# A change to a kernel

A Trainium2 kernel in raw Bass. Each change is traced through the code before it is run; then its result is given, and at the end why.

## The inputs

From the reference program:

~~~python
D_MODEL = 1024
BATCH = 1
SEQ = 512
DEPTH = 1
CONV_CH = D_MODEL
CONV_K = 31
HEAD_DIM = 128
N_HEADS = D_MODEL // HEAD_DIM
DELTA_W = N_HEADS * HEAD_DIM
SHORT_CONV = 5
N_DIR = 2
CHUNK = 64
D_FF = -(-8 * D_MODEL // (3 * 256)) * 256
PLE_DIM = 256
NORM_EPS = 1e-6
LN_EPS = 1e-5
IN_SIZES = (CONV_CH, CONV_CH, DELTA_W, DELTA_W, DELTA_W, DELTA_W,
            N_DIR * N_HEADS, N_DIR * N_HEADS, D_MODEL, D_MODEL)
IN_TOTAL = sum(IN_SIZES)
POOL_WINDOWS = (2, 4, 8, 16)
POOL_WIDTH = D_MODEL // 2
POOL_GROUP = POOL_WIDTH // len(POOL_WINDOWS)
HEAD_DIM_2 = 64
N_HEADS_2 = (D_MODEL // 2) // HEAD_DIM_2
N_KV_HEADS = 2
ATTN_WIDTH = N_HEADS_2 * HEAD_DIM_2
KV_WIDTH = N_KV_HEADS * HEAD_DIM_2
WINDOW = 128
BLOCK = 128
ROPE_THETA = 500000.0
ROT_DIM = HEAD_DIM_2 // 4
MIX_WIDTH = POOL_WIDTH + ATTN_WIDTH
IN_WIDTH = POOL_WIDTH + ATTN_WIDTH + 2 * KV_WIDTH
D_FF_2 = 2816
EPS = 1e-6
NEG_INF = -1e30
_drawn_inputs = setup_inputs
def setup_inputs(seed=0):
    out = dict(first_inputs(seed))
    for name, value in second_inputs(seed + 1).items():
        if name != "x":
            out[name + "_2"] = value
    return out
def setup_inputs(seed=0):
    import zlib
    import numpy as np
    out = dict(_drawn_inputs(seed))
    spreads = {}
    factors = {'conv_dw_b': 5.456,
     'conv_ln_b': 8.0,
     'delta_norm_g': 3.019,
     'g_pl': 5.85,
     'sinks_2': 5.755,
     'ffn2_post_2': 3.535}
    for name, (base, spread) in spreads.items():
        noise = np.random.default_rng([zlib.crc32(name.encode()), seed]).standard_normal(out[name].shape)
        drawn = base * np.exp(spread * noise) if base else spread * noise
        out[name] = __import__('jax').numpy.asarray(drawn.astype(out[name].dtype))
    for name, factor in factors.items():
        out[name] = (out[name] * factor).astype(out[name].dtype)
    return out
~~~

## The kernel

This version passes the check below. Parts that the changes do not touch are left out, as marked.

~~~python
import numpy as np
import concourse.bass as bass
from concourse import mybir
from contextlib import ExitStack
F32 = mybir.dt.float32
F32R = mybir.dt.float32r
ALU = mybir.AluOpType
ACT = mybir.ActivationFunctionType
P = 128
T = 512
D = 1024
KT = D // P
FT = 2816 // P
KH = FT // 2
H = 8
HH = 4
NC = T // P
CK = 31
CP = CK // 2
SK = 5
SP_ = SK // 2
W64 = 64
LEVELS = 6
PT_ = 4
HD2 = 64
NB = T // P
ROT = HD2 // 4
THETA = 500000.0
POOL_W = (2, 4, 8, 16)
NEG = -1e30
EPS = 1e-6
LN_EPS = 1e-5
VEC = ["g_mix", "conv_b", "ln_g", "ln_b", "g_ffn", "g_pl", "g_plp", "g_final",
       "ffn1_pre", "ffn1_post", "mix_pre", "mix_post", "ffn2_pre", "ffn2_post"]
NV = len(VEC) + CK
C_ID, C_ONE, C_TRI, C_LVL, C_I64 = 0, P, 2 * P, 4 * P, 4 * P + 2 * LEVELS * W64
C_END = C_I64 + W64
# ... lines 38 to 45 left out
    for lv in range(LEVELS):
# ... lines 47 to 55 left out
def mixer_table():
    perm = np.zeros((P, P), np.float32)
    for h in range(0, P, HD2):
        for d in range(ROT // 2):
            perm[h + d + ROT // 2, h + d] = -1.0
            perm[h + d, h + d + ROT // 2] = 1.0
    q, k = np.arange(P)[:, None], np.arange(2 * P)[None, :]
    band = np.where((k > q) & (k <= q + P), 0.0, NEG)
    t = np.arange(16)
    edge = np.concatenate([1.0 / np.minimum(t + 1, w) for w in POOL_W])
    return np.concatenate([perm, band, np.broadcast_to(edge, (P, 64))], 1).astype(np.float32)
class Units:
    def __init__(self):
        self.src, self.cols, self.at = [], [], {}
    def add(self, name, src, cols):
        self.at[name] = len(self.src)
        self.src.append(src)
        self.cols.append(cols)
class Outs:
    def __init__(self):
        self.reader, self.at = [], {}
    def add(self, name, reader):
        self.at[name] = len(self.reader)
        self.reader.append(reader)
    def count(self, o):
        return self.reader[:o + 1].count(self.reader[o])
def build(nc, a, out):
    ctx = ExitStack()
    with ctx:
        sems = {}
        def S(name):
            if name not in sems:
                sems[name] = ctx.enter_context(nc.semaphore(name))
            return sems[name]
        ALL = 212832
        base = [nc.sbuf_base + (-nc.sbuf_base) % 32]
        first = base[0]
        def at(name, cols, dtype=F32, offset=None, shape=None):
            if offset is None:
                offset = base[0]
                base[0] += cols * 4 + (-cols * 4) % 32
            assert offset + cols * 4 <= first + ALL, (name, offset + cols * 4 - first - ALL)
            return nc.alloc_sbuf_tensor_at(name, shape or [P, cols], dtype, offset=offset)
        UC = KH * P
# ... lines 100 to 102 left out
        A_OFF = base[0]
        a_hi = at("a_hi", KT * T, F32R, shape=[P, KT, T])
        a_lo = at("a_lo", KT * T, F32R, shape=[P, KT, T])
        X_OFF = base[0]
# ... lines 107 to 117 left out
        R_OFF = base[0]
# ... lines 119 to 121 left out
        id64 = consts[:, C_I64:C_I64 + W64]
        def v(name, t):
            return vec[:, t, VEC.index(name):VEC.index(name) + 1]
        base[0] = R_OFF
        PAD = T + 2 * CP
# ... lines 127 to 133 left out
        gat = at("gat", 6 * 64, shape=[P, 6, NC, 16])
        D_OFF = base[0]
        J = 2 * HH
        en = at("en", J * P, shape=[P, J, P])
        et = at("et", J * P, shape=[P, J, P])
        lc = at("lc", J * W64, shape=[P, J, W64])
        ls = at("ls", 2 * J * W64, shape=[P, 2, J, W64])
        tb = at("tb", J * W64, shape=[P, J, W64])
        ub = at("ub", J * W64, shape=[P, J, W64])
# ... lines 143 to 147 left out
        qd = at("qd", J * P, shape=[P, J, P])
# ... lines 149 to 169 left out
        PW = 16
# ... lines 171 to 174 left out
        Q_OFF = base[0]
# ... lines 176 to 190 left out
        pg = ctx.enter_context(nc.psum_tensor("pg", [P, 2, T], F32))
        pA = ctx.enter_context(nc.psum_tensor("pA", [P, J, P], F32))
        pB = ctx.enter_context(nc.psum_tensor("pB", [P, J, P], F32))
        pC = ctx.enter_context(nc.psum_tensor("pC", [P, J, P], F32))
        c0 = pC[:, 0:HH, :].rearrange("p (j a) b -> p (j a b)", a=1).rearrange("p (j c) -> p j c", c=W64)
        c1 = pC[:, HH:J, :].rearrange("p (j a) b -> p (j a b)", a=1).rearrange("p (j c) -> p j c", c=W64)
        spill_g = nc.dram_tensor("spill_g", [16, P, T], F32, kind="Internal").ap()
        spill_z = nc.dram_tensor("spill_z", [H, P, T], F32, kind="Internal").ap()
        spill_p = nc.dram_tensor("spill_p", [KT, P, T], F32, kind="Internal").ap()
        U = Units()
# ... lines 201 to 206 left out
        def qkv_units(half):
            for h in range(HH * half, HH * half + HH):
                for i in range(3):
                    U.add(("qkv", 3 * h + i), a["w_in"][(2 + i) * KT + h], KT * P)
# ... lines 211 to 219 left out
        def ffn_units(f):
            for m in range(FT):
                U.add(("fg" + f, m), a["w_gu" + f][m], KT * P)
                U.add(("fu" + f, m), a["w_gu" + f][FT + m], KT * P)
            for m in range(KT):
                for i in range(2):
                    U.add(("fd" + f, 2 * m + i), a["w_dn" + f][m, i], KH * P)
        MIX = [("mk", 0), ("mv", 0), ("mq", 0), ("mq", 1), ("mq", 2), ("mu", 3), ("mq", 3),
               ("mu", 2), ("mu", 1), ("mu", 0)]
        MFILL = MIX[5:]
        COL = {"mu": 0, "mq": 4, "mk": 8, "mv": 9}
# ... lines 231 to 234 left out
        for key in MIX:
# ... lines 236 to 239 left out
        N_UNITS = len(U.src)
        O = Outs()
        AUX = {}
        def aux(key, reader):
            O.add(key, reader)
            AUX[key] = len(AUX)
# ... lines 246 to 287 left out
        def ffn_outs(f, nu):
            for m in range(FT):
                O.add(("fg" + f, m), "D")
                if m == 0:
                    aux(("n", nu), "A")
                O.add(("fu" + f, m), "D")
            for m in range(KT):
                O.add(("fd" + f, m), "D" if f == "0" else "A")
# ... lines 296 to 303 left out
        MAUX = {2: [("rp", 3)], 8: [("rp", 4), ("yp", 3)], 11: [("yp", 2)], 14: [("yp", 1)]}
# ... lines 305 to 314 left out
        for i, key in enumerate(MFILL):
            O.add(key, "D")
            for k in MAUX.get(3 * i + 2, []):
                aux(k, "D" if k[0] == "rp" else "A")
        aux(("yp", 0), "A")
        aux(("n", 8), "A")
        aux(("n", 9), "A")
        for i in range(KT):
            O.add(("mo", i), "A")
        aux(("n", 10), "A")
        ffn_outs("2", 11)
        aux(("n", 12), "A")
        NORMS = [KT] * 8 + [PT_] * 2 + [KT] * 3
        SQ = [sum(NORMS[:i]) for i in range(len(NORMS))]
        AD = [sum(NORMS[:i]) - i for i in range(len(NORMS))]
        TAPS = [(2 * pr + i, j) for pr in range(KT // 2) for j in range(CK) for i in range(2)]
        taps_unit = 12
        A_, B_ = 3, 4
        GAP = [20, 10, 4] + [A_, B_] * (LEVELS - 1) + [5, 4, 4, 4, 10]
        TAP = [0, 4, 0] + [0, 5] * (LEVELS - 1) + [0, 2, 5, 5, 4]
        UNIT = 3 * KT
        assert sum(GAP) == 4 * UNIT and taps_unit * (KT - 2) + 4 * sum(TAP) >= len(TAPS)
        def cslot(t):
            return cacc[:, t, :] if t < 2 else cpad[:, t - 2, 0:T]
        def wait(eng, name, value):
            if not isinstance(value, int) or value > 0:
                eng.wait_ge(S(name), value)
        def ev_wait(eng, key):
            o = O.at[key]
            eng.wait_ge(S("ev" + O.reader[o]), O.count(o))
        def unit_out(eng, key, n=None):
            eng.wait_ge(S("gemm"), (U.at[key] if n is None else n) + 1)
        def aux_out(eng, key):
            eng.wait_ge(S("aux"), AUX[key] + 1)
        def bank(key):
            return pg[:, O.at[key] % 2, :]
        def quad(ap, n=HH):
            return ap.rearrange("p (n c) -> p n c", n=n)
        pa2 = pA[:, :, :].rearrange("p (b h k) c -> p b h (k c)", b=2, h=2)
        pb2 = pB[:, :, :].rearrange("p (b h k) c -> p b h k c", b=2, h=2)
        pc2 = pC[:, :, :].rearrange("p (b k) c -> p b (k c)", b=2)
        def chunk(d, r):
            return r if d == 0 else NC - 1 - r
        def filler(R):
            name, i = (("gate", 4 * R) if R < 4 else ("z", 4 * (R - 4)) if R < 6 else ("co", 4 * (R - 6)))
            return [(name, i + f) for f in range(4)]
        def parts(R, g):
            q, end = sum(GAP[:g]), sum(GAP[:g + 1])
            while q < end:
                f = q // UNIT
                e = min(end, (f + 1) * UNIT)
                yield filler(R)[f], q - f * UNIT, e - f * UNIT
                q = e
        def filled(R, g):
            return [key for key, q, e in parts(R, g) if e == UNIT]
        tmps = (tmp1, tmp2)
        SETS = ["h", "conv", "o", "ffn0", "pg", "ffn1", "mix", "out", "ffn2"]
        def set_count(s, t):
            return SETS.index(s) * KT + t + 1
# ... lines 374 to 376 left out
            def load(n, src=None, i=0):
                if not (isinstance(i, int) and n < 4):
                    sp.wait_ge(S("w_lo"), n - 3 + 4 * i)
                sp.dma_start(w_raw[:, n % 4, 0:U.cols[n]], U.src[n] if src is None else src)\
                    .then_inc(S(f"w_in{n % 4}"), 16)
            def side(t, src, ready):
                sp.wait_ge(S(ready[0]), ready[1])
                sp.dma_start(tmps[t % 2][:], src).then_inc(S(f"side{t % 2}"), 16)
            def ev(key):
                return ("ev" + O.reader[O.at[key]], O.count(O.at[key]))
# ... lines 387 to 438 left out
        def _(pe):
            def begin(key):
                o = O.at[key]
                if o >= 2:
                    q = o - 2
                    pe.wait_ge(S("ev" + O.reader[q]), O.count(q))
                return pg[:, o % 2, :]
            def products(n, act, k_n, dst, w_of, part=None, first=True, last=True, ready=None):
                hi, lo = act
                todo = [(k, w, b) for k in range(k_n) for w, b in ((w_hi, hi), (w_hi, lo), (w_lo, hi))]
                for q in range(*(part or (0, len(todo)))):
                    k, w, b = todo[q]
                    if ready and q % 3 == 0:
                        pe.wait_ge(S(ready[0]), ready[1] + k)
                    ins = pe.matmul(dst, w_of(w, n % 2, k), b(k), start=first and q == 0,
                                    stop=last and q == len(todo) - 1)
                return ins
            def fresh(s):
                return ("a_lo", set_count(s, 0))
            def w_tile(w, slot, k):
                return w[:, slot, k * P:(k + 1) * P]
            def act_a(k0=0):
                return (lambda k: a_hi[:, k0 + k, :]), (lambda k: a_lo[:, k0 + k, :])
            def unit(key, act=None, part=None, ready=None):
                n = U.at[key]
                if part is None or part[0] == 0:
                    pe.wait_ge(S("w_lo"), n + 1)
                    begin(key)
                ins = products(n, act or act_a(), KT, bank(key), w_tile, part, ready=ready)
                if part is None or part[1] == UNIT:
                    ins.then_inc(S("gemm"), 1)
            def column_sums(key, src, lhs=ones):
                pe.matmul(begin(key), lhs, src, start=True, stop=True).then_inc(S("aux"), 1)
# ... lines 472 to 501 left out
            for d in range(2):
                pe.matmul(quad(dst[:, 0:64], NC)[:, :, d * 8:d * 8 + 8], tri[d], gat[:, 0, :, d * 8:d * 8 + 8],
                          start=True, stop=True)
            pe.matmul(quad(dst[:, 64:128], NC), ones, gat[:, 0], start=True, stop=True).then_inc(S("aux"), 1)
            def qkv(half):
                for hh in range(HH + 1):
# ... lines 508 to 517 left out
                    if hh:
# ... lines 519 to 528 left out
                        ins.then_inc(S("aux"), 1)
            def gap(R, g):
                for key, q, e in parts(R, g):
                    unit(key, part=(q, e))
            halves = (slice(0, W64), slice(W64, P))
            def small(dst, lhs, rhs):
                for j in range(J):
                    for s in halves:
                        ins = pe.matmul(dst[s, j, :], lhs[s, j, :], rhs[s, j, :] if rhs is not None else id64[s, :],
                                        start=True, stop=True)
                return ins
            def delta(R):
                half, r = divmod(R, NC)
                prob = [(j, j // HH, j % HH, chunk(j // HH, r)) for j in range(J)]
                wait(pe, "g_all", 1)
                wait(pe, "o_acc", R)
                for j, d, hh, c in prob:
                    g_col = gat[:, 0, c, d * 8 + HH * half + hh:d * 8 + HH * half + hh + 1]
                    ins = pe.matmul(pA[:, j, :], g_col.to_broadcast([P, P]), tri[d], start=True, stop=True)
                ins.then_inc(S("grow"), 1)
                for j, d, hh, c in prob:
                    tok = slice(c * P, (c + 1) * P)
                    ins = pe.matmul(pB[:, j, :], kT[:, hh, tok], kT[:, hh, tok], start=True, stop=True)
                ins.then_inc(S("gram"), 1)
                gap(R, 0)
                pe.wait_ge(S("eg"), R + 1)
                for j, d, hh, c in prob:
                    tok = slice(c * P, (c + 1) * P)
                    ins = pe.matmul(pA[:, j, :], kT[:, hh, tok], qT[:, hh, tok], start=True, stop=True)
                ins.then_inc(S("kq"), 1)
                gap(R, 1)
                for lv in range(LEVELS):
                    pe.wait_ge(S("ls"), LEVELS * R + lv + 1)
                    if lv == 0:
                        wait(pe, "s_upd", (NC - 1) * half + r)
                        small(c0, ls[:, 0], None).then_inc(S("y"), 1)
                        gap(R, 2)
                        continue
                    pe.wait_ge(S("t_upd"), LEVELS * R + lv)
                    small(c0, ls[:, lv % 2], ub).then_inc(S("y"), 1)
                    gap(R, 2 * lv + 1)
                    pe.wait_ge(S("ycp"), LEVELS * R + lv)
                    small(c1, tb, yb).then_inc(S("uy"), 1)
                    small(c0, yb, tb).then_inc(S("yt"), 1)
                    gap(R, 2 * lv + 2)
                pe.wait_ge(S("t_upd"), LEVELS * (R + 1))
                lo, hi = halves
                for j in range(J):
                    s, b = (hi, lo) if j < HH else (lo, hi)
                    ins = pe.matmul(c0[b, j, :], en[s, j, b], en[s, j, s], start=True, stop=True)
                ins.then_inc(S("yf"), 1)
                gap(R, 13)
                pe.wait_ge(S("ycp"), LEVELS * (R + 1))
                for j in range(J):
                    b = lo if j < HH else hi
                    ins = pe.matmul(c1[b, j, :], tb[b, j, :], yb[b, j, :], start=True, stop=True)
                ins.then_inc(S("u12"), 1)
                gap(R, 14)
                pe.wait_ge(S("u12s"), R + 1)
                pe.wait_ge(S("kb"), R + 1)
# ... lines 589 to 636 left out
            def norm(nu, key=None):
                pe.wait_ge(S("add"), AD[nu] + KT - 1)
                column_sums(("n", nu), acc[:])
            def ffn(f, nu, s):
                def step(i):
                    for j in range(4):
# ... lines 643 to 651 left out
                        products(U.at[(nm, j // 2)], act_a(), KT, dst, w_tile,
                                 ready=fresh(s) if isinstance(i, int) and j == 0 else None).then_inc(S("gemm"), 1)
                        if isinstance(i, int) and i == 0 and j == 0:
                            norm(nu)
# ... lines 656 to 674 left out
            def rotate(i):
                if i == 0:
                    pe.wait_ge(S("in_c2"), 16)
                ev_wait(pe, ("mq", i - 1) if i else ("mk", 0))
                column_sums(("rp", i), zq[:, i], perm)
            def pooled(g):
                pe.wait_ge(S("wd"), PT_ - g)
                column_sums(("yp", g), wd[:, g], wpool[:, g])
# ... lines 683 to 697 left out
            def scores(s):
                i, n = divmod(s, NB)
                pe.wait_ge(S("qk2"), i + 2)
                wait(pe, "smask", s - 1)
                k0 = 1 if n == 0 else 0
                pe.matmul(pa2[:, s % 2, :, k0 * P:2 * P], qk2[:, i, n * P:(n + 1) * P],
                          kz[:, :, (n - 1 + k0) * P:(n + 1) * P], start=True, stop=True).then_inc(S("scores"), 1)
            def turn(s):
                k0 = 1 if s % NB == 0 else 0
                pe.wait_ge(S("prob"), s + 1)
                wait(pe, "ptcp", s - 1)
                for h in range(2):
                    for kb_ in range(k0, 2):
                        ins = pe.transpose(pb2[:, s % 2, h, kb_, :], sm[:, s % 3, h, kb_ * P:(kb_ + 1) * P], ident)
                ins.then_inc(S("turn"), 1)
# ... lines 713 to 738 left out
            def norm4(nu):
                pe.wait_ge(S("add"), AD[nu] + PT_ - 1)
                column_sums(("n", nu), acc[:])
# ... lines 742 to 749 left out
        def _(act):
            def hi(n, i=0, cols=None):
                act.wait_ge(S(f"w_in{n % 4}"), 16 * (n // 4 + 1) + 16 * i)
                if not (isinstance(i, int) and n < 2):
                    act.wait_ge(S("gemm"), n - 1 + 4 * i)
                c = U.cols[n] if cols is None else cols
                act.activation(w_hi[:, n % 2, 0:c], w_raw[:, n % 4, 0:c], ACT.Copy).then_inc(S("w_hi"), 1)
            def after(key):
                n = U.at[key]
                unit_out(act, key)
                if n + 2 < N_UNITS:
                    hi(n + 2)
            def square(nu, t, src):
                if t == 0:
                    wait(act, "recip", nu)
                    dst = acc[:]
                else:
                    wait(act, "add", AD[nu] + t - 2 if t > 2 else 0)
                    dst = sq[:, t % 2, :]
                act.activation(dst, src, ACT.Square).then_inc(S("sq"), 1)
            def root(nu):
                aux_out(act, ("n", nu))
                act.activation(acc[:], bank(("n", nu)), ACT.Sqrt, scale=1.0 / (P * NORMS[nu]), bias=eps_t[:, 0:1])\
                    .then_inc(S("evA"), 1)
            def high_o(h):
                act.wait_ge(S("on_z"), h + 1)
                act.activation(a_hi[:, h], oT[:, h], ACT.Copy).then_inc(S("a_hi"), 1)
            def root_o(h):
                aux_out(act, ("on", h))
                if h >= 2:
                    act.wait_ge(S("on_g"), h - 1)
                act.activation((acc, rstd)[h % 2][:], bank(("on", h)), ACT.Sqrt, scale=1.0 / P,
                               bias=eps_t[:, 0:1]).then_inc(S("evA"), 1)
# ... lines 783 to 811 left out
            act.wait_ge(S("in_g"), 16)
            act.activation(gat[:, 5, 0, :], gate_p[:, 0:16], ACT.Exp).then_inc(S("gA"), 1)
            act.wait_ge(S("gD"), 1)
            act.activation(gat[:, 2], gat[:, 3], ACT.Exp).then_inc(S("gA"), 1)
            act.wait_ge(S("gA"), 2)
            act.activation(gat[:, 4], gat[:, 2], ACT.Ln, bias=1.0).then_inc(S("gA"), 1)
            ev_wait(act, ("ab",))
            act.activation(gat[:, 1], gat[:, 1], ACT.Sigmoid).then_inc(S("gA"), 1)
            aux_out(act, ("gc",))
            b = bank(("gc",))
            act.activation(gat[:, 2], quad(b[:, 0:64], NC), ACT.Copy).then_inc(S("gA"), 1)
            act.activation(gat[:, 4], quad(b[:, 64:128], NC), ACT.Copy).then_inc(S("evA"), 1)
            act.wait_ge(S("gA"), 5)
            act.activation(gat[:, 3], gat[:, 2], ACT.Exp).then_inc(S("gA"), 1)
            ev_wait(act, ("gc",))
            act.activation(gat[:, 5], gat[:, 4], ACT.Exp).then_inc(S("gA"), 1)
            act.wait_ge(S("gD"), 3)
            act.activation(gat[:, 4], gat[:, 4], ACT.Exp).then_inc(S("g_all"), 1)
            def qkv(half):
                def padded(h, i):
                    key = ("qkv", 3 * h + i)
                    after(key)
                    if h == 0 and i == 0:
                        act.wait_ge(S("a_lo"), KT)
                        act.wait_ge(S("spp"), 16)
                    wait(act, "stap", SK * (3 * (h - 1) + i + 1))
                    act.activation(pad[:, i, SP_:SP_ + T], bank(key), ACT.Copy).then_inc(S("evA"), 1)
                def silu(h, i):
                    act.wait_ge(S("stap"), SK * (3 * h + i + 1))
                    y = sacc[:, h % 2, i]
                    act.activation(y, y, ACT.Silu).then_inc(S("silu"), 1)
                    if i < 2:
                        act.wait_ge(S("silu"), 3 * h + i + 1)
                        if h:
                            aux_out(act, ("l2", h - 1, i))
                        act.activation(sq[:, i, :], y, ACT.Square).then_inc(S("l2sq"), 1)
                for hh in range(HH + 1):
# ... lines 849 to 854 left out
                    if hh:
                        silu(h - 1, 2)
                        for i, s in enumerate((float(P), 1.0)):
                            aux_out(act, ("l2", h - 1, i))
                            wait(act, "qk_fin", 2 * (h - 2) + i + 1)
                            act.activation(l2r[:, i, :], bank(("l2", h - 1, i)), ACT.Sqrt, scale=s,
                                           bias=eps_t[:, 1 + i:2 + i]).then_inc(S("evA"), 1)
                    if hh < HH:
# ... lines 863 to 866 left out
                    if hh:
                        if half and hh == 1:
                            act.wait_ge(S("bv"), 4)
                            act.wait_ge(S("kb"), 4)
# ... lines 871 to 875 left out
            spilled = [0]
            def gap(R, g):
                for key in filled(R, g):
                    after(key)
                    if key[0] == "co":
                        continue
                    k = spilled[0]
                    spilled[0] += 1
                    if k >= 2:
                        act.wait_ge(S(f"spill{k % 2}"), 16 * (k // 2))
                    else:
                        ev_wait(act, ("gla", 6 + k))
                    func, dst = (ACT.Sigmoid, spill_g[key[1]]) if key[0] == "gate" else (ACT.Silu, spill_z[key[1]])
                    act.activation(tmps[k % 2][:], bank(key), func).then_inc(S("evA"), 1)
                    ev_wait(act, key)
                    act.dma_start(dst, tmps[k % 2][:]).then_inc(S(f"spill{k % 2}"), 16)
            lo, hi_ = slice(0, W64), slice(W64, P)
            def delta(R):
                half, r = divmod(R, NC)
                act.wait_ge(S("pre"), 2 * R + 1)
                act.activation(en[:], en[:], ACT.Exp, scale=-1.0).then_inc(S("en"), 1)
                act.wait_ge(S("pre"), 2 * R + 2)
                act.activation(et[:], et[:], ACT.Exp).then_inc(S("et"), 1)
                wait(act, "o", R)
                act.activation(qd[:], pA[:], ACT.Exp).then_inc(S("eg"), 1)
                act.wait_ge(S("L"), R + 1)
                wait(act, "ls", LEVELS * R)
                act.activation(lc[lo], en[lo, :, lo], ACT.Copy)
                act.activation(lc[hi_], en[hi_, :, hi_], ACT.Copy).then_inc(S("lc"), 1)
                for g in range(3):
                    gap(R, g)
                for lv in range(1, LEVELS):
                    act.wait_ge(S("y"), LEVELS * R + lv + 1)
                    act.activation(yb[:], c0, ACT.Copy).then_inc(S("ycp"), 1)
                    gap(R, 2 * lv + 1)
                    gap(R, 2 * lv + 2)
                act.wait_ge(S("yf"), R + 1)
                act.activation(yb[lo, 0:HH], c0[lo, 0:HH], ACT.Copy)
                act.activation(yb[hi_, HH:J], c0[hi_, HH:J], ACT.Copy).then_inc(S("ycp"), 1)
                gap(R, 13)
                gap(R, 14)
                act.wait_ge(S("wt"), R + 1)
                act.activation(kb[:, 0:HH], pA[:, 0:HH], ACT.Copy, scale=-1.0)
                act.activation(kb[:, HH:J], pA[:, HH:J], ACT.Copy, scale=-1.0).then_inc(S("wtcp"), 1)
                gap(R, 15)
                act.wait_ge(S("vn"), R + 1)
                act.activation(bv[:, 0:HH], pB[:, 0:HH], ACT.Copy)
                act.activation(bv[:, HH:J], pB[:, HH:J], ACT.Copy).then_inc(S("vcp"), 1)
                gap(R, 16)
                gap(R, 17)
            qkv(0)
            for R in range(4):
                delta(R)
            qkv(1)
            aux_out(act, ("mean",))
            act.activation(acc[:], bank(("mean",)), ACT.Copy, scale=1.0 / D).then_inc(S("evA"), 1)
            for t in range(KT):
                act.wait_ge(S("xc"), t + 1)
                if t > 2:
                    act.wait_ge(S("cva"), t - 2)
                act.activation(rstd[:] if t == 0 else sq[:, t % 2, :], cslot(t), ACT.Square).then_inc(S("cvs"), 1)
            delta(4)
            aux_out(act, ("var",))
            act.activation(acc[:], bank(("var",)), ACT.Sqrt, scale=1.0 / D, bias=eps_t[:, 3:4]).then_inc(S("evA"), 1)
            delta(5)
            for t in range(KT):
                act.wait_ge(S("xn"), t + 1)
                act.activation(cslot(t), cslot(t), ACT.Silu, scale=v("ln_g", t), bias=v("ln_b", t))\
                    .then_inc(S("ca"), 1)
            for t in range(KT):
# ... lines 946 to 965 left out
            def xset(s, t, g, nu):
                act.activation(a_hi[:, t], x[:, t], ACT.Copy, scale=v(g, t)).then_inc(S("a_hi"), 1)
                square(nu, t, x[:, t])
            for t in range(KT):
# ... lines 970 to 1006 left out
            def rope_tables():
                act.wait_ge(S("rope"), 1)
                act.activation(rsin[:], rcos[:], ACT.Sin).then_inc(S("rsin"), 1)
                act.wait_ge(S("rsin"), 1)
                act.activation(rcos[:], rpos[:].bitcast(F32), ACT.Sin, scale=-1.0, bias=gate_p[:, 58:59])\
                    .then_inc(S("rsin"), 1)
# ... lines 1013 to 1026 left out
            def post(nu, k, s, g, nu2):
                root(nu)
                if s:
                    for t in range(KT):
                        act.wait_ge(S("xu"), KT * k + t + 1)
                        xset(s, t, g, nu2)
# ... lines 1033 to 1041 left out
            def prob(s):
                k0 = P if s % NB == 0 else 0
                act.wait_ge(S("bias"), s + 1)
                for h in range(2):
                    y = sm[:, s % 3, h, k0:]
                    act.activation(y, y, ACT.Exp, scale=HD2 ** -0.5, bias=sml[:, 1, s, h:h + 1],
                                   accum_out=sml[:, 2, s, h:h + 1])
                act.activation(sml[:, 3, s], sml[:, 3, s], ACT.Exp).then_inc(S("exp"), 1)
            def pt_copy(s):
                k0 = 1 if s % NB == 0 else 0
                act.wait_ge(S("turn"), s + 1)
                wait(act, "values", s - 1)
                act.activation(ptb[:, s % 2, :, k0:], pb2[:, s % 2, :, k0:], ACT.Copy).then_inc(S("ptcp"), 1)
            def pooled(g):
                aux_out(act, ("yp", g))
                act.activation(mo[:, g], bank(("yp", g)), ACT.Copy, scale=gate_p[:, 46 + g:47 + g])\
                    .then_inc(S("evA"), 1)
                ev_wait(act, ("yp", g))
                square(8, PT_ - 1 - g, mo[:, g])
# ... lines 1061 to 1091 left out
        def _(dve):
            def lo(n, i=0, cols=None):
                dve.wait_ge(S("w_hi"), n + 1 + 4 * i)
                c = U.cols[n] if cols is None else cols
                dve.tensor_tensor(w_lo[:, n % 2, 0:c], w_raw[:, n % 4, 0:c],
                                  w_hi[:, n % 2, 0:c].bitcast(F32), ALU.subtract).then_inc(S("w_lo"), 1)
            def after(key):
                if U.at[key] + 2 < N_UNITS:
                    lo(U.at[key] + 2)
            def recip(nu):
                ev_wait(dve, ("n", nu))
                dve.reciprocal(rstd[:], acc[:]).then_inc(S("recip"), 1)
                dve.wait_ge(S("recip"), nu + 1)
            def low(s, t, src, scale=None):
                dve.wait_ge(S("a_hi"), set_count(s, t))
                if scale is None:
                    ins = dve.tensor_tensor(a_lo[:, t], src, a_hi[:, t].bitcast(F32), ALU.subtract)
                else:
                    ins = dve.scalar_tensor_tensor(a_lo[:, t], src, scale, a_hi[:, t].bitcast(F32),
                                                   ALU.mult, ALU.subtract)
                ins.then_inc(S("a_lo"), 1)
# ... lines 1113 to 1128 left out
            dve.wait_ge(S("p_hi"), 1)
            dve.tensor_tensor(p_lo[:], praw[:], p_hi[:].bitcast(F32), ALU.subtract).then_inc(S("p_lo"), 1)
            lo(0)
            lo(1)
# ... lines 1133 to 1167 left out
            dt = gate_p[:, 16:32].unsqueeze(1).to_broadcast([P, NC, 16])
            dve.tensor_tensor(gat[:, 2], ab[:, :, 0:16], dt, ALU.add).then_inc(S("gd"), 1)
            dve.tensor_copy(gat[:, 1], ab[:, :, 16:32]).then_inc(S("evD"), 1)
            dve.wait_ge(S("gd"), 1)
            dve.scalar_tensor_tensor(gat[:, 3], gat[:, 2], -1.0, gat[:, 2], ALU.mult, ALU.min).then_inc(S("gd"), 1)
            dve.wait_ge(S("gd"), 2)
            dve.tensor_scalar(gat[:, 0], gat[:, 2], 0.0, None, ALU.max).then_inc(S("gD"), 1)
            dve.wait_ge(S("gD"), 1)
            dve.wait_ge(S("gA"), 3)
            dve.tensor_tensor(gat[:, 0], gat[:, 0], gat[:, 4], ALU.add).then_inc(S("gD"), 1)
            dve.wait_ge(S("gD"), 2)
            ea = gat[:, 5, 0, :].unsqueeze(1).to_broadcast([P, NC, 16])
            dve.scalar_tensor_tensor(gat[:, 0], gat[:, 0], -1.0, ea, ALU.mult, ALU.mult).then_inc(S("g_raw"), 1)
            dve.wait_ge(S("gA"), 7)
            dve.tensor_tensor(gat[:, 4], gat[:, 4], gat[:, 2], ALU.subtract).then_inc(S("gD"), 1)
            dve.tensor_tensor(gat[:, 3], gat[:, 3], gat[:, 1], ALU.mult).then_inc(S("g_k"), 1)
            def qkv(half):
                def short_taps(h, i):
                    n = 3 * h + i
                    ev_wait(dve, ("qkv", n))
                    if h == 0 and i == 0:
                        dve.wait_ge(S("in_s"), 16)
                        dve.wait_ge(S("pzero"), 1)
                    y = sacc[:, h % 2, i]
                    if i < 2:
                        wait(dve, "qk_fin", 2 * (h - 2) + i + 1)
                    else:
                        if h >= 2:
                            dve.wait_ge(S("aux"), AUX[("tr", h - 2, 1)] + 1)
                    for j in range(SK):
                        src, w = pad[:, i, j:j + T], swt[:, i * H + h, j:j + 1]
                        if j == 0:
                            ins = dve.tensor_scalar(y, src, w, None, ALU.mult)
                        else:
                            dve.wait_ge(S("stap"), SK * n + j)
                            ins = dve.scalar_tensor_tensor(y, src, w, y, ALU.mult, ALU.add)
                        ins.then_inc(S("stap"), 1)
                for hh in range(HH + 1):
                    h = HH * half + hh
                    if hh < HH:
                        after(("qkv", 3 * h))
                        if hh == 0 and half:
                            dve.wait_ge(S("o"), 4)
                            dve.memset(pad[:, :, 0:SP_], 0.0)
# ... lines 1212 to 1214 left out
                    if hh:
                        for i, dst in enumerate((qT, kT)):
                            ev_wait(dve, ("l2", h - 1, i))
                            dve.reciprocal(l2r[:, i, :], l2r[:, i, :]).then_inc(S("l2i"), 1)
                            dve.wait_ge(S("l2i"), 2 * (h - 1) + i + 1)
                            if half and hh == 1:
                                dve.wait_ge(S("qdm"), 4)
                            dve.tensor_tensor(dst[:, hh - 1], sacc[:, (h - 1) % 2, i], l2r[:, i, :], ALU.mult)\
                                .then_inc(S("qk_fin"), 1)
                    if hh < HH:
                        after(("qkv", 3 * h + 1))
                        short_taps(h, 1)
                        after(("qkv", 3 * h + 2))
                        short_taps(h, 2)
            def gap(R, g):
                done = (filled(R, g - 1) if g else []) + (filled(R, g) if g == len(GAP) - 1 else [])
                for key in done:
                    after(key)
                    if key[0] == "co":
                        t = key[1]
                        unit_out(dve, key)
                        dve.wait_ge(S(f"side{t % 2}"), 16 * (t // 2 + 1))
                        dve.tensor_tensor(ya[:, t], bank(key), tmps[t % 2][:], ALU.mult).then_inc(S("evD"), 1)
                if R < 4:
                    taps(TAP[g])
            lo_, hi_ = slice(0, W64), slice(W64, P)
            def delta(R):
                half, r = divmod(R, NC)
                def scal(k, j):
                    d, hh = divmod(j, HH)
                    q = d * 8 + HH * half + hh
                    return gat[:, k, chunk(d, r), q:q + 1]
                dve.wait_ge(S("grow"), R + 1)
                if r == 0:
                    dve.wait_ge(S("g_all"), 1)
                    dve.wait_ge(S("aux"), AUX[("tr", HH * half + HH - 1, 1)] + 1)
                    dve.wait_ge(S("evA"), O.count(O.at[("tr", HH * half + HH - 1, 1)]))
                wait(dve, "vn", R)
                for j in range(J):
                    ins = dve.tensor_scalar(en[:, j], pA[:, j], scal(2, j), 0.0, ALU.subtract, ALU.max)
                ins.then_inc(S("pre"), 1)
                wait(dve, "o", R)
                for j in range(J):
                    ins = dve.tensor_scalar(et[:, j], pA[:, j], scal(2, j), 0.0, ALU.subtract, ALU.min)
                ins.then_inc(S("pre"), 1)
                dve.wait_ge(S("gram"), R + 1)
                dve.wait_ge(S("en"), R + 1)
                for j in range(J):
                    ins = dve.scalar_tensor_tensor(en[:, j], pB[:, j], scal(1, j), en[:, j], ALU.mult, ALU.mult)
                ins.then_inc(S("L"), 1)
                gap(R, 0)
                gap(R, 1)
                dve.wait_ge(S("y"), LEVELS * R + 1)
                i64 = id64.unsqueeze(1).to_broadcast([P, J, W64])
                dve.tensor_tensor(ub[:], i64, c0, ALU.subtract).then_inc(S("u_upd"), 1)
                dve.tensor_tensor(tb[:], i64, ls[:, 0], ALU.subtract).then_inc(S("t_upd"), 1)
                dve.wait_ge(S("kq"), R + 1)
                dve.wait_ge(S("etm"), R + 1)
                for d in range(2):
                    s = slice(d * HH, d * HH + HH)
                    ins = dve.tensor_tensor(et[:, s], pA[:, s], et[:, s], ALU.mult)
                ins.then_inc(S("qk"), 1)
                gap(R, 2)
                for lv in range(1, LEVELS):
                    gap(R, 2 * lv + 1)
                    dve.wait_ge(S("uy"), (LEVELS - 1) * R + lv)
                    if lv < LEVELS - 1:
                        dve.tensor_tensor(ub[:], ub[:], c1, ALU.subtract).then_inc(S("u_upd"), 1)
                    else:
                        dve.tensor_tensor(en[lo_, :, lo_], ub[lo_], c1[lo_], ALU.subtract)
                        dve.tensor_tensor(en[hi_, :, hi_], ub[hi_], c1[hi_], ALU.subtract).then_inc(S("u_upd"), 1)
                    dve.wait_ge(S("yt"), (LEVELS - 1) * R + lv)
                    dve.tensor_tensor(tb[:], tb[:], c0, ALU.subtract).then_inc(S("t_upd"), 1)
                    gap(R, 2 * lv + 2)
                dve.wait_ge(S("yf"), R + 1)
                dve.memset(en[hi_, 0:HH, lo_], 0.0)
                dve.memset(en[lo_, HH:J, hi_], 0.0)
                gap(R, 13)
                dve.wait_ge(S("u12"), R + 1)
                dve.tensor_scalar(en[lo_, 0:HH, hi_], c1[lo_, 0:HH], -1.0, None, ALU.mult)
                dve.tensor_scalar(en[hi_, HH:J, lo_], c1[hi_, HH:J], -1.0, None, ALU.mult).then_inc(S("u12s"), 1)
                for g in range(14, 17):
                    gap(R, g)
                dve.wait_ge(S("o"), R + 1)
                for d in range(2):
                    c = chunk(d, r)
                    dst = oT[:, HH * half:HH * half + HH, c * P:(c + 1) * P]
                    src = pA[:, d * HH:d * HH + HH]
                    if r < NC // 2:
                        ins = dve.tensor_copy(dst, src)
# ... lines 1305 to 1326 left out
            for t in range(KT):
                dve.tensor_tensor(cslot(t), cslot(t), acc[:], ALU.subtract).then_inc(S("xc"), 1)
            delta(4)
            ev_wait(dve, ("var",))
# ... lines 1331 to 1414 left out
                def step(k, ins):
                    ins.then_inc(S("ra"), 1)
                    dve.wait_ge(S("ra"), k)
# ... lines 1418 to 1482 left out
            def evac(key, dst):
                unit_out(dve, key)
                dve.tensor_tensor(dst, bank(key), rstd[:], ALU.mult).then_inc(S("evD"), 1)
            def mixed(key):
                after(key)
                if key == ("mk", 0):
                    recip(7)
                name, i = key
                dst = {"mk": zq[:, 0], "mv": zv[:], "mq": zq[:, 1 + i] if name == "mq" else None,
                       "mu": up[:, i, PW:] if name == "mu" else None}[name]
                evac(key, dst)
# ... lines 1494 to 1500 left out
            def bias(s):
# ... lines 1502 to 1514 left out
                dve.wait_ge(S("sneg"), s + 1)
                dve.tensor_tensor(sml[:, 3, s], sml[:, 1, s], nsink[:, i], ALU.subtract).then_inc(S("bias"), 1)
            def normed(s):
                k0 = P if s % NB == 0 else 0
                dve.wait_ge(S("exp"), s + 1)
                dve.tensor_tensor(sml[:, 4, s], sml[:, 2, s], sml[:, 3, s], ALU.add).then_inc(S("den"), 1)
                dve.wait_ge(S("den"), 2 * s + 1)
                dve.reciprocal(sml[:, 4, s], sml[:, 4, s]).then_inc(S("den"), 1)
                dve.wait_ge(S("den"), 2 * s + 2)
                for h in range(2):
                    y = sm[:, s % 3, h, k0:]
                    ins = dve.tensor_scalar(y, y, sml[:, 4, s, h:h + 1], None, ALU.mult)
                ins.then_inc(S("prob"), 1)
            def means(g):
                w, u = win[:, g % 2, PW:], up[:, g, PW:]
                dve.wait_ge(S("win"), PT_ - g)
                dve.scalar_tensor_tensor(wd[:, g], w, 1.0 / POOL_W[g], u, ALU.mult, ALU.subtract)\
                    .then_inc(S("wdm"), 1)
                dve.tensor_tensor(tmp1[:, 0:16], w[:, 0:16], edge[:, g], ALU.mult).then_inc(S("wdm"), 1)
                dve.wait_ge(S("wdm"), 2 * (PT_ - g))
                dve.tensor_tensor(wd[:, g, 0:16], tmp1[:, 0:16], u[:, 0:16], ALU.subtract).then_inc(S("wd"), 1)
                dve.wait_ge(S("wd"), PT_ - g)
            MEANS = {7: 3, 10: 2, 13: 1, 16: 0}
# ... lines 1538 to 1567 left out
        def _(pool):
            def adds(nu):
                for t in range(1, NORMS[nu]):
                    pool.wait_ge(S("sq"), SQ[nu] + t + 1)
                    wait(pool, "add", AD[nu] + t - 1)
                    pool.tensor_tensor(acc[:], acc[:], sq[:, t % 2, :], ALU.add).then_inc(S("add"), 1)
            def delta(R):
                half, r = divmod(R, NC)
                def toks(k, d):
                    q = d * 8 + HH * half
                    return gat[:, k, chunk(d, r), q:q + HH].unsqueeze(2).to_broadcast([P, HH, P])
                def level(lv):
                    pool.wait_ge(S("lc"), R + 1)
                    wait(pool, "y", LEVELS * R + lv - 1)
                    if lv == 2:
                        pool.wait_ge(S("t_upd"), LEVELS * R + 1)
                    q = C_LVL + lv * 2 * W64
                    mask = quad(consts[:, q:q + 2 * W64], 2).unsqueeze(2).to_broadcast([P, 2, HH, W64])
                    pool.tensor_tensor(ls[:, lv % 2].rearrange("p (d h) c -> p d h c", d=2),
                                       lc[:].rearrange("p (d h) c -> p d h c", d=2), mask, ALU.mult)\
                        .then_inc(S("ls"), 1)
                pool.wait_ge(S("et"), R + 1)
                for d in range(2):
                    s = slice(d * HH, d * HH + HH)
                    ins = pool.tensor_tensor(et[:, s], et[:, s], tri[d].unsqueeze(1).to_broadcast([P, HH, P]), ALU.mult)
                ins.then_inc(S("etm"), 1)
                level(0)
                level(1)
                pool.wait_ge(S("eg"), R + 1)
                for d in range(2):
                    s, c = slice(d * HH, d * HH + HH), chunk(d, r)
                    ins = pool.tensor_tensor(qd[:, s], qd[:, s], qT[:, :, c * P:(c + 1) * P], ALU.mult)
                ins.then_inc(S("qdm"), 1)
                pool.wait_ge(S("g_k"), 1)
                wait(pool, "s", (NC - 1) * half + r)
                wait(pool, "vn", R)
                level(2)
                for dst, src, k, name, lv in ((kb, ktok, 3, "kb", 3), (bv, vtok, 1, "bv", 4), (kt, ktok, 4, "kt", 5)):
                    if name != "kb":
                        wait(pool, "o", R)
                    for d in range(2):
                        ins = pool.tensor_tensor(dst[:, d * HH:d * HH + HH], src[:, :, chunk(d, r), :], toks(k, d),
                                                 ALU.mult)
                    ins.then_inc(S(name), 1)
                    level(lv)
            pool.wait_ge(S("in_c"), 16)
            adds(0)
            adds(1)
            for R in range(4):
# ... lines 1617 to 1619 left out
                delta(R)
            pool.wait_ge(S("tap"), len(TAPS))
            for t in range(1, KT):
                wait(pool, "csum", t - 1)
# ... lines 1624 to 1649 left out
def kernel(**inputs):
    import concourse.bacc as bacc
    from concourse.bass_utils import run_bass_kernel_spmd
    def tiles(w):
        k, n = w.shape
        return np.ascontiguousarray(w.reshape(k // P, P, n // P, P).transpose(2, 1, 0, 3).reshape(n // P, P, k))
    def cols(w):
        return np.ascontiguousarray(w.T.reshape(w.shape[1] // P, P, w.shape[0]).transpose(1, 0, 2))
    f = {k: np.asarray(w) for k, w in inputs.items()}
    w_in = f["w_in"][0]
    pre = 2 * D + 4 * D
# ... lines 1661 to 1676 left out
    def down(w):
        return np.ascontiguousarray(w.reshape(2, KH, P, KT, P).transpose(3, 0, 2, 1, 4).reshape(KT, 2, P, KH * P))
    pairs = np.concatenate([np.arange(HD2) + HD2 * h for i in range(4) for h in (i, i + 4)])
    w2, half = f["w_in_2"][0], D // 2
# ... lines 1681 to 1704 left out
    a = {n: nc.dram_tensor("in_" + n, w.shape, mybir.dt.from_np(w.dtype), kind="ExternalInput").ap()
         for n, w in arrays.items()}
    out = nc.dram_tensor("out", (KT, P, T), F32, kind="ExternalOutput").ap()
# ... lines 1708 to 1712 left out
~~~

## The check

Each version is built for the chip and then run in the instruction-level simulator with its race detector on. The run must end, and the outputs must be finite and agree with the reference within bounds. A version can fail by a data race, a semaphore race, a deadlock, NaN or inf, wrong values, a read of memory that it has not written, or a refusal by the build. The simulator fills memory that was never written with NaN and refuses most reads of bytes that still belong to an earlier tile. The race detector takes semaphore waits and drains, with what follows from them, as order. Queue order serves between TensorE's matmuls and transposes, except in the row-tile case below; on another engine it does not order a compute instruction's write after an earlier compute instruction's read, whatever the distance. It also counts as data races, when nothing orders them, two engines on one PSUM bank and 32-partition quadrant, reads included; two matmuls from different row tiles of one tiling mode into one bank and quadrant; and two Pool instructions in which different Q7 cores both read or both write the same 16 partitions, the cores being counted from each operand's start partition. A wait on an engine's compute instruction covers its earlier compute instructions. Most reads of SBUF or PSUM bytes last written under another tensor's name are refused, padding included.

## Change 1, to the kernel above

~~~diff
--- before.py
+++ after.py
@@ -329,8 +329,8 @@
         AD = [sum(NORMS[:i]) - i for i in range(len(NORMS))]
         TAPS = [(2 * pr + i, j) for pr in range(KT // 2) for j in range(CK) for i in range(2)]
         taps_unit = 12
-        A_, B_ = 3, 4
-        GAP = [20, 10, 4] + [A_, B_] * (LEVELS - 1) + [5, 4, 4, 4, 10]
+        A_, B_ = 3, 5
+        GAP = [16, 12, 4] + [A_, B_] * (LEVELS - 1) + [4, 5, 6, 6, 3]
         TAP = [0, 4, 0] + [0, 5] * (LEVELS - 1) + [0, 2, 5, 5, 4]
         UNIT = 3 * KT
         assert sum(GAP) == 4 * UNIT and taps_unit * (KT - 2) + 4 * sum(TAP) >= len(TAPS)
@@ -552,6 +552,7 @@
                 ins.then_inc(S("gram"), 1)
                 gap(R, 0)
                 pe.wait_ge(S("eg"), R + 1)
+                pe.wait_ge(S("pre"), 2 * R + 2)
                 for j, d, hh, c in prob:
                     tok = slice(c * P, (c + 1) * P)
                     ins = pe.matmul(pA[:, j, :], kT[:, hh, tok], qT[:, hh, tok], start=True, stop=True)
@@ -892,31 +893,33 @@
             lo, hi_ = slice(0, W64), slice(W64, P)
             def delta(R):
                 half, r = divmod(R, NC)
+                act.wait_ge(S("grow"), R + 1)
+                wait(act, "o", R)
+                act.activation(qd[:], pA[:], ACT.Exp).then_inc(S("eg"), 1)
                 act.wait_ge(S("pre"), 2 * R + 1)
                 act.activation(en[:], en[:], ACT.Exp, scale=-1.0).then_inc(S("en"), 1)
                 act.wait_ge(S("pre"), 2 * R + 2)
                 act.activation(et[:], et[:], ACT.Exp).then_inc(S("et"), 1)
-                wait(act, "o", R)
-                act.activation(qd[:], pA[:], ACT.Exp).then_inc(S("eg"), 1)
                 act.wait_ge(S("L"), R + 1)
                 wait(act, "ls", LEVELS * R)
                 act.activation(lc[lo], en[lo, :, lo], ACT.Copy)
                 act.activation(lc[hi_], en[hi_, :, hi_], ACT.Copy).then_inc(S("lc"), 1)
-                for g in range(3):
-                    gap(R, g)
+                gap(R, 0)
+                gap(R, 1)
                 for lv in range(1, LEVELS):
                     act.wait_ge(S("y"), LEVELS * R + lv + 1)
                     act.activation(yb[:], c0, ACT.Copy).then_inc(S("ycp"), 1)
+                    gap(R, 2 * lv)
                     gap(R, 2 * lv + 1)
-                    gap(R, 2 * lv + 2)
                 act.wait_ge(S("yf"), R + 1)
                 act.activation(yb[lo, 0:HH], c0[lo, 0:HH], ACT.Copy)
                 act.activation(yb[hi_, HH:J], c0[hi_, HH:J], ACT.Copy).then_inc(S("ycp"), 1)
+                gap(R, 12)
                 gap(R, 13)
-                gap(R, 14)
                 act.wait_ge(S("wt"), R + 1)
                 act.activation(kb[:, 0:HH], pA[:, 0:HH], ACT.Copy, scale=-1.0)
                 act.activation(kb[:, HH:J], pA[:, HH:J], ACT.Copy, scale=-1.0).then_inc(S("wtcp"), 1)
+                gap(R, 14)
                 gap(R, 15)
                 act.wait_ge(S("vn"), R + 1)
                 act.activation(bv[:, 0:HH], pB[:, 0:HH], ACT.Copy)
@@ -1227,7 +1230,8 @@
                         after(("qkv", 3 * h + 2))
                         short_taps(h, 2)
             def gap(R, g):
-                done = (filled(R, g - 1) if g else []) + (filled(R, g) if g == len(GAP) - 1 else [])
+                done = [] if g % 2 and g < len(GAP) - 1 else \
+                    [key for q in range(max(g - 2 + g % 2, 0), g + g % 2) for key in filled(R, q)]
                 for key in done:
                     after(key)
                     if key[0] == "co":
@@ -1264,10 +1268,11 @@
                 ins.then_inc(S("L"), 1)
                 gap(R, 0)
                 gap(R, 1)
+                dve.wait_ge(S("ls"), LEVELS * R + 1)
+                i64 = id64.unsqueeze(1).to_broadcast([P, J, W64])
+                dve.tensor_tensor(tb[:], i64, ls[:, 0], ALU.subtract)
                 dve.wait_ge(S("y"), LEVELS * R + 1)
-                i64 = id64.unsqueeze(1).to_broadcast([P, J, W64])
-                dve.tensor_tensor(ub[:], i64, c0, ALU.subtract).then_inc(S("u_upd"), 1)
-                dve.tensor_tensor(tb[:], i64, ls[:, 0], ALU.subtract).then_inc(S("t_upd"), 1)
+                dve.tensor_tensor(ub[:], i64, c0, ALU.subtract).then_inc(S("t_upd"), 1)
                 dve.wait_ge(S("kq"), R + 1)
                 dve.wait_ge(S("etm"), R + 1)
                 for d in range(2):
@@ -1586,13 +1591,13 @@
                     pool.tensor_tensor(ls[:, lv % 2].rearrange("p (d h) c -> p d h c", d=2),
                                        lc[:].rearrange("p (d h) c -> p d h c", d=2), mask, ALU.mult)\
                         .then_inc(S("ls"), 1)
+                level(0)
+                level(1)
                 pool.wait_ge(S("et"), R + 1)
                 for d in range(2):
                     s = slice(d * HH, d * HH + HH)
                     ins = pool.tensor_tensor(et[:, s], et[:, s], tri[d].unsqueeze(1).to_broadcast([P, HH, P]), ALU.mult)
                 ins.then_inc(S("etm"), 1)
-                level(0)
-                level(1)
                 pool.wait_ge(S("eg"), R + 1)
                 for d in range(2):
                     s, c = slice(d * HH, d * HH + HH), chunk(d, r)
~~~

### Trace

1. Hunks in order.
- GAP/B_: redistributes filler products over the 18 gaps; TAP is unchanged.
- PE delta: adds a wait on `pre` 2R+2 before the kq matmuls into pA.
- ACT delta: the qd Exp of pA moves to the front, behind `grow` R+1 and `o` R. The `gap` calls shift.
- DVE gap: filler bookkeeping is batched at even gaps and at 17.
- DVE delta: tb is computed behind `ls` before ub. ub now carries `t_upd`, and the lv-0 `u_upd` increment goes.
- Pool delta: level(0) and level(1) move ahead of the et mask.

2. Does GAP still satisfy the assert? 16+12+4 = 32, 5*(3+5) = 40, 4+5+6+6+3 = 24, in total 96 = 4*24. The entries are 3+10+5 = 18, as before. The TAP sum is untouched. The assert holds.

3. Where do fillers complete? The running sums are 16, 28, 32, 35, 40, 43, 48, 51, 56, 59, 64, 67, 72, 76, 81, 87, 93, 96. So f0 ends in gap 1, f1 in 6, f2 in 12 and f3 in 17. Starts are f0 in gap 0, f1 in 1, f2 in 7 and f3 in 13.

4. Are all gaps visited once on ACT? Gaps 0 and 1, then 2lv and 2lv+1 for lv 1..5 give 2..11, then 12, 13, then 14, 15, then 16, 17. All 18 are there. ACT reaches gap 6 after the lv=3 `y` wait, and PE ended gap 6 before issuing that `y`. Gap 12 on ACT comes after `yf`, which PE issues after its own gap 12. Neither waits on work that PE holds behind ACT.

5. DVE batching: g=0 gives an empty range, g=2 gives 0 and 1, g=8 gives 6 and 7, g=14 gives 12 and 13, g=16 gives 14 and 15, g=17 gives 16 and 17. Odd gaps below 17 handle no filler. So f0 is handled at 2, f1 at 8, f2 at 14 and f3 at 17. Each handling enables a later unit: f0's `lo` feeds f2, which PE starts in gap 7; f1's feeds f3 in gap 13; f2's feeds the next round's f0, except in rounds 3 and 7. At gap 2, DVE needs ACT's `hi` from ACT gap 1, which waits for the unit's load and for f0 in PE gap 1, before PE's `ls` wait. PE can reach each point, so no cycle appears. The DVE call of gap 17 is in left-out lines.

6. PE's added wait: can kq overwrite pA while DVE still reads it? Formerly `eg` implied both `pre` counts through ACT. Now `eg` no longer does, and `pe.wait_ge(S("pre"), 2 * R + 2)` restores it. DVE's two `pre` increments depend on `grow`, `vn` R, `o` R and earlier rounds, none of which PE owes behind this wait. The write after read is closed.

7. ACT's moved Exp: is pA written when it is read? The `ins.then_inc(S("grow"), 1)` sits on the last of the eight pA matmuls, so `act.wait_ge(S("grow"), R + 1)` covers the data. For qd, `wait(act, "o", R)` keeps the previous round's reader ahead of the write. The data side is in order.

8. Who else touches pA in that window? pA is [P, 8, 128] fp32, which is 4096 bytes, or two 2 KiB banks on all four quadrants. DVE runs:
- `dve.wait_ge(S("grow"), R + 1)`, `wait(dve, "vn", R)`
- `dve.tensor_scalar(en[:, j], pA[:, j], ...)` for j 0..7, then `pre`
- `wait(dve, "o", R)`, then the et series reading pA[:, j], then `pre`.
ACT runs `act.activation(qd[:], pA[:], ACT.Exp)` once `grow` is R+1. Does anything put one before the other?

9. Take R=0. ACT's waits before the Exp are `grow` 1 (`wait` with 0 emits nothing for `o`). DVE's waits before en are `grow` 1, `g_all` 1 and the transpose-related `aux` and `evA` counts. Those come from ACT's earlier qkv and gate work, so they precede the Exp and do not follow it. DVE does not wait on `eg` anywhere before its 16 reads. ACT waits on `pre` 1 and 2 only after the Exp. So ACT's read and DVE's reads of both banks are unordered in either direction.

10. Does a read against a read matter? The Trainium skill's PSUM page says that two different engines on one bank and 32-partition quadrant at once collide, ScalarE reading against VectorE reading included, with mostly wrong data for the readers. The check counts that as a data race. Before the change, `act.wait_ge(S("pre"), 2 * R + 2)` stood in front of the Exp and kept all DVE reads earlier. That edge is gone. R=1..7 repeat the pattern: `o` R and `vn` R refer to the previous round and order nothing within this one.

11. Remaining DVE change: tb reads ls[:, 0] behind `ls` 6R+1, which is level(0)'s increment. tb's old PE reader was u12 of round R-1, which DVE already waited for. PE's lv=1 waits `t_upd` 6R+1 on ub, and a wait on ub's instruction covers the earlier tb. Pool's level(2) waits the same value before rewriting ls[:, 0]. No printed line waits on `u_upd`. The tb/ub order closes.

12. Pool's move: level(0) waits `lc` R+1 and `y` 6R-1, and the latter covers round R-1's lv=4 read of ls[:, 0]. `lc` needs `L`, which needs `en` and `gram`; none needs `etm`. ACT issues et's Exp before lc, so the mask still follows. No cycle arises.

13. Weighing: gap accounting, semaphores and the tb/ub move hold on the printed lines. The moved Exp leaves ACT and DVE both reading pA's two banks after the same `grow`, with no edge on any schedule, first in delta(0). The forecast is a data race reported there as a PSUM bank conflict.

Verdict before the run: it fails with a data race (chance of passing: 3 in 100).

### Result

The version failed with a data race.

~~~text
PsumBankConflict: PSUM bank conflict (core 0): DVE READ(pA) and the earlier Activation READ(pA) both use PSUM bank 2, partitions 0-31, and nothing orders them: the earlier instruction is Activation instruction #136 and engine DVE is only synchronized with Activation instructions through #135.
Prior Instruction I-10090 : ACT Activation wait:S[grow]>=1 out=[dt.float32@qd_83_set:[[1024, 128], [1, 1024]]] in=[dt.float32@pA_set:[[1024, 128], [1, 1024]], 0, 1, 0] func=ActivationFunctionType.Exp  update:S[eg]++1
Current Instruction I-12497 : DVE TensorScalarPtr wait:S[evA]>=47 out=[dt.float32@en_72_set:[[1024, 128], [1, 128]]] in=[dt.float32@pA_set:[[1024, 128], [1, 128]], dt.float32@gat_71_set+128:[[384, 128], [1, 1]], 0] op0=AluOpType.subtract reverse0=False op1=AluOpType.max reverse1=False apply_transpose=False is_tensor_scalar_addr=False is_scalar_tensor_tensor=False is_tensor_tensor_scan=False negate_second_output=False 
~~~

## Trying a fix

Steps 8 to 10 found this fault. The prior instruction is ACT's Exp, `wait:S[grow]>=1`, reading pA into qd. The current one is DVE's subtract and max into en, `wait:S[evA]>=47`. Bank 2 is pA's; DVE is synchronized only through Activation #135, and the Exp is #136.

~~~diff
--- before.py
+++ after.py
@@ -1250,4 +1250,5 @@
                     return gat[:, k, chunk(d, r), q:q + 1]
                 dve.wait_ge(S("grow"), R + 1)
+                dve.wait_ge(S("eg"), R + 1)
                 if r == 0:
                     dve.wait_ge(S("g_all"), 1)
~~~

The Exp's own increment makes `eg` R+1, so all 16 DVE reads of pA now follow ACT's read, in every round. The moved Exp stays first. It needs only `grow` R+1 and `o` R, neither owed by DVE behind the new wait, so no printed cycle appears. Left-out lines around rounds 4 to 7, or a tensor sharing bytes with qd, could still hide a second fault; the printed tb, ls and filler orders hold, so passing is likely. Chance of passing: 86 in 100.

The patched version passed the check.

The run confirms that the `eg` wait on DVE, ahead of its subtractions from pA, leaves no conflict the check can see; the patched version was not run on a chip. The patch cures the fault and keeps the moved Exp first. It gives up any start of those DVE reads before the Exp ends. Putting ACT's `pre` 2R+2 wait back in front of the Exp would also order them, but takes that move back.

## Why change 1 failed

The rule comes from the check and the Trainium skill's PSUM page: two engines on one bank and quadrant conflict, reads included. In the original kernel ACT's wait for both `pre` increments, placed before the Exp, put DVE's reads first.

Reads that overlap in time can spoil the results on a chip: that page measured ScalarE-read with VectorE-read collisions raising `PSUM_COLLISION` with mostly wrong data. This kernel's failing version was not run on one.

The trace in hindsight. Steps 8 to 10 decided it. Step 9 has one false attribution: of the `aux` and `evA` counts it says "Those come from ACT's earlier qkv and gate work", but `aux` is incremented by PE, as in `column_sums`; the conclusion stands, since `evA` orders DVE only behind ACT instructions before the Exp. The sums of step 3, the ranges of step 5 and the counts 6R-1 and 6R+1 recount correctly. Step 5 left DVE's gap 17 call to omitted lines. The patched version keeps the new GAP, the batching, the `tb`/`ub` order and the Pool move, and its run settles those doubts for the simulator. No second fault was reported.

To carry over. When a PSUM access, even a read, moves ahead of a wait on its engine, check whether that wait also kept it apart from another engine's accesses, reads included, to the same bank and quadrant; a shared producer semaphore such as `grow` orders neither reader against the other.
